# A change to a kernel

A Trainium2 kernel in raw Bass. Each change is traced through the code before it is run; then its result is given, and at the end why.

## The inputs

From the reference program:

~~~python
D_MODEL = 2048
BATCH = 1
SEQ = 512
DEPTH = 2
D_MIX = D_MODEL
BR = D_MIX // 4
CONV_A_WIDTH = 3
ATT_HEADS = 8
ATT_HEAD_DIM = BR // ATT_HEADS
DILATIONS = ((128, 1), (512, 4), (2048, 16))
BLK = 128
REL_BUCKETS = 32
REL_MAX_DIST = 2048
LRU_HEADS = 8
LRU_HEAD_DIM = BR // LRU_HEADS
CONV_C_WIDTH = 4
LRU_C = 8.0
S5_CH = 16
S5_GROUPS = BR // S5_CH
S5_STATE = 64
N_IN = 4 * BR + 4 * BR + 2 * BR + 2 * BR
ALPHA = (2 * DEPTH) ** 0.25
BETA = (8 * DEPTH) ** -0.25
LN_EPS = 1e-5
kernel_name = "hybrid_parallel_conv_dilattn_rglru_s5"
~~~

The reference program's inputs, by name, type and shape:

~~~text
x: float32 [1, 512, 2048]
c: float32 [1, 2048]
rel_bias: float32 [32, 8]
w_ada: float32 [2, 2048, 6144]
b_ada: float32 [2, 6144]
w_in: float32 [2, 2048, 6144]
conv_a: float32 [2, 3, 512]
conv_c: float32 [2, 4, 512]
conv_c_b: float32 [2, 512]
lru_wa: float32 [2, 8, 64, 64]
lru_ba: float32 [2, 512]
lru_wx: float32 [2, 8, 64, 64]
lru_bx: float32 [2, 512]
lru_lambda: float32 [2, 512]
s5_lam_re: float32 [2, 32, 64]
s5_lam_im: float32 [2, 32, 64]
s5_log_dt: float32 [2, 32]
s5_b_re: float32 [2, 32, 64, 16]
s5_b_im: float32 [2, 32, 64, 16]
s5_c_re: float32 [2, 32, 16, 64]
s5_c_im: float32 [2, 32, 16, 64]
s5_d: float32 [2, 512]
s5_w_glu: float32 [2, 512, 512]
s5_b_glu: float32 [2, 512]
w_out: float32 [2, 2048, 2048]
ln_g: float32 [2, 2048]
ln_b: float32 [2, 2048]
~~~

## The kernel

This version passes the check below. Parts that the changes do not touch are left out, as marked.

~~~python
import math
from contextlib import ExitStack
import numpy as np
import concourse.bass as bass
from concourse import mybir
F32 = mybir.dt.float32
F32R = mybir.dt.float32r
I32 = mybir.dt.int32
ALU = mybir.AluOpType
ACT = mybir.ActivationFunctionType
AX_X = mybir.AxisListType.X
P = 128
D = 2048
S = 512
DEPTH = 2
BR = D // 4
KT = D // P
CT = BR // P
ST = S // P
N_IN = 12 * BR
HEADS = 8
HD = BR // HEADS
# ... lines 23 to 26 left out
ALPHA = (2 * DEPTH) ** 0.25
# ... lines 28 to 31 left out
LRU_C = 8.0
GELU_C = math.sqrt(2 / math.pi)
UNITS = ("d_u", "c_x", "q", "k", "v", "c_g", "d_g", "a_c", "a_x", "b_g", "a_g", "a_b")
COLUMN = dict(a_b=0, a_c=1, a_x=2, a_g=3, q=4, k=5, v=6, b_g=7, c_x=8, c_g=9, d_u=10, d_g=11)
# ... lines 36 to 42 stand in the diff
OUT_K = (4, 5, 2, 3, 0, 1, 6, 7)
AHEAD_OF_GLU = 6
EARLY_K = [2 * kk + j for kk in OUT_K[:AHEAD_OF_GLU] for j in range(2)]
OP_PLACE = {2 * kk + j: 2 * i + j for i, kk in enumerate(OUT_K) for j in range(2)}
ADA_RING = 4
PRO_RING = 7
# ... lines 49 to 65 left out
    def __init__(self, sem, per=0, first=0):
        self.sem, self.per, self.first, self.local = sem, per, first, 0
    def at(self, n, step=0):
        return step * self.per + (self.first + n)
class Line:
    def __init__(self, eng):
        self.eng, self.step, self.last = eng, 0, None
    def __call__(self, ins, sig, n=1):
        ins.then_inc(sig.sem, n)
        sig.local += n
        self.last = sig
        return ins
    def settle(self):
        self.eng.wait_ge(self.last.sem, self.last.at(self.last.local, self.step))
    def enter(self, step, *sigs):
        self.step = step
        for s in sigs:
            s.local = 0
def trunk(nc, A, out):
# ... lines 85 to 87 left out
    with ExitStack() as ctx:
        def sb(name, shape, dt=F32):
            return ctx.enter_context(nc.sbuf_tensor(name, shape, dt))
        def signal(name, per=0, first=0):
            return Signal(ctx.enter_context(nc.semaphore(name)), per, first)
        op_hi = sb("op_hi", [P, KT, S], F32R)
        op_lo = sb("op_lo", [P, KT, S], F32R)
        y_t = sb("y_t", [P, KT, S])
        z = y_t[:, :, :].rearrange("p (s n) t -> p s (n t)", s=ST)
        raw = sb("raw", [P, NRAW, KH * P])
        w_hi = sb("w_hi", [P, NHL, KH * P], F32R)
        w_lo = sb("w_lo", [P, NHL, KH * P], F32R)
# ... lines 100 to 116 left out
        ident = sb("ident", [P, P])
# ... lines 118 to 129 left out
        hs = sb("hs", [P, 2, KT])
# ... lines 131 to 158 left out
        out_hi = [w_hi[:, 0, :], w_hi[:, 1, :], w_hi_x[:, 0, :], w_hi_x[:, 1, :]]
        out_lo = [w_lo[:, 0, :], w_lo[:, 1, :], w_lo_x[:, 0, :], w_lo_x[:, 1, :]]
# ... lines 161 to 165 left out
        hf = work[:, 16:18, :]
# ... lines 167 to 182 left out
        bank = [ctx.enter_context(nc.psum_tensor(f"bank{i}", [P, S], F32)) for i in range(8)]
# ... lines 184 to 198 left out
        pro_in = [signal(f"pro_in{i}") for i in range(PRO_RING)]
        pro_used = signal("pro_used")
# ... lines 201 to 203 left out
        layers = []
        for l in range(DEPTH):
            s, n = Layer(), f"_{l}"
            s.raw_in = [signal(f"raw_in{i}" + n, HALF // NRAW * 16) for i in range(NRAW)]
            s.hi_done = signal("hi_done" + n, HALF)
            s.hi_used = signal("hi_used" + n, HALF, NHL)
            s.neg_done = signal("neg_done" + n, HALF)
            s.lo_in = [signal(f"lo_in{i}" + n, HALF // NHL * 16) for i in range(NHL)]
            s.raw_used = signal("raw_used" + n, HALF, NRAW)
            s.mm_done = signal("mm_done" + n, HALF, NHL)
# ... lines 214 to 219 left out
            s.scale_sum = signal("scale_sum" + n) if l < DEPTH - 1 else None
# ... lines 221 to 235 left out
            s.ada = KT * len(ADA_CHUNKS[l])
            s.ada_in = [signal(f"ada_in{i}" + n, s.ada // ADA_RING * 16) for i in range(ADA_RING)]
            s.ada_used = signal("ada_used" + n, s.ada, ADA_RING)
            s.from_one = [s.c_done, s.p_copy, s.pv_done, s.step_end, *s.gate_used, *s.free]
# ... lines 240 to 245 stand in the diff
            s.glu_mm = signal("glu_mm" + n)
            s.glu_t = signal("glu_t" + n)
            s.diag = signal("diag" + n)
# ... lines 249 to 251 left out
            s.ln_in = signal("ln_in" + n) if l == DEPTH - 1 else None
# ... lines 253 to 257 left out
            s.xn = signal("xn" + n)
            layers.append(s)
        w_in_v = A["w_in"].rearrange("l (k p) n -> l p k n", p=P)
# ... lines 261 to 268 left out
        def unit_copied(eng, s, name, ct):
            u = UNITS.index(name)
# ... lines 271 to 273 left out
        def _(sp):
# ... lines 275 to 288 left out
            for l in range(DEPTH):
                parameters(l)
            for a in range(4 * KT):
                chunk, k = a // KT, a % KT
# ... lines 293 to 302 left out
                if a >= PRO_RING:
                    sp.wait_ge(pro_used.sem, a - PRO_RING + 1)
                sp.dma_start(pro_ring[(a - 1) % PRO_RING],
                             w_ada_v[0, k, :, 0:4 * BR * 2].rearrange("p (i n) -> p i n", i=2)
# ... lines 307 to 317 stand in the diff
                    for i, name in enumerate(("s5_b_re", "s5_b_im")):
                        src = A[name][l].rearrange("(s g) p c -> (g p) s c", g=2)
                        sp.dma_start(s5_raw[:, i, :].rearrange("p (s c) -> p s c", s=SQ),
                                     src[:, step * SQ:(step + 1) * SQ, :]).then_inc(s.s5_in.sem, 16)
# ... lines 322 to 333 left out
                def bias_loads(step):
                    if step:
                        sp.wait_ge(s.to_act.sem, s.to_act.at(2, step - 1))
                    elif l:
                        sp.wait_ge(layers[l - 1].mm_done.sem, layers[l - 1].mm_done.at(W_OUT, CT))
                    for h in range(2):
                        sp.dma_start(bias_t[:, h, :], bias_d[step * 2 + h]).then_inc(s.mix_in.sem, 16)
                def ada_load(a, step, src):
                    sp.wait_ge(s.ada_used.sem, s.ada_used.at(a + 1 - ADA_RING, step))
                    sp.dma_start(ada_in[:, a % ADA_RING, :], src).then_inc(s.ada_in[a % ADA_RING].sem, 16)
# ... lines 344 to 354 stand in the diff
                                sp.wait_ge(pro_used.sem, 4 * KT)
                            s5_loads(0)
                            lru_loads(0)
                            bias_loads(0)
                        if step < CT - 1:
# ... lines 360 to 363 left out
                        for place in range(ADA_PLACES):
                            if max(3 * place // 2 + 1, 1 + place, 2 - step) == n:
                                for a in range(place * per_place, (place + 1) * per_place):
                                    of, part = ADA_CHUNKS[l][a // KT]
                                    ada_load(a, step, w_ada_v[of, a % KT, :, step * S + part * P:(step + 1) * S + part * P])
                    if step < CT - 1:
                        s5_loads(step + 1)
                def scale_pair(pair):
                    for a in (2 * pair, 2 * pair + 1):
                        at = 16 * P + S * (a // KT)
                        ada_load(a, CT, w_ada_v[l + 1, a % KT, :, at:at + S])
                for n in range(W_OUT):
                    chunk, kk = n // 8, OUT_K[n % 8]
                    sp.wait_ge(s.raw_used.sem, s.raw_used.at(n + 1 - NRAW, CT))
                    sp.dma_start(raw[:, n % NRAW, :].rearrange("p (k n) -> p k n", k=2),
                                 w_out_v[l, :, 2 * kk:2 * kk + 2, chunk * S:(chunk + 1) * S])\
                        .then_inc(s.raw_in[n % NRAW].sem, 16)
                    for pair in range(CT * KT // 2 if l < DEPTH - 1 else 0):
                        if n == (pair if pair < 2 else PAIRS_AT[pair - 2] + NRAW):
                            scale_pair(pair)
                    if n == NRAW - 1:
                        sp.wait_ge(s.step_end.sem, s.step_end.at(0, CT))
                        sp.dma_start(w_glu, A["s5_w_glu"][l].rearrange("(k p) n -> p k n", p=P))\
                            .then_inc(s.glu_in.sem, 16)
                    if n == 10:
                        sp.wait_ge(s.op_hi.sem, 2 * KT)
                        sp.wait_ge(s.op_lo.sem, 2 * KT)
# ... lines 391 to 394 left out
                    for i, name in ((0, "ln_g"), (1, "ln_b")):
                        if l and n == 11 + i:
                            sp.wait_ge(s.gb_mm.sem, 4)
                            sp.dma_start(ln_prev[:, i, :], A[name][l - 1].partition_broadcast(P))\
                                .then_inc(s.z_in.sem, 16)
                        if l == DEPTH - 1 and n == 10 + ST + i:
# ... lines 401 to 406 stand in the diff
                else:
                    for t in range(ST):
                        sp.wait_ge(s.xn.sem, t + 1)
# ... lines 410 to 412 left out
        def _(pool):
            for sig in (*layers[0].from_one, *layers[1].from_one):
                pool.sem_inc(sig.sem, 1)
            pool.memset(ident[:, :], 0.0).then_inc(const_done.sem, 1)
# ... lines 417 to 419 left out
            pool.affine_select(out=ident[:, :], in_=ident[:, :], compare_op=ALU.not_equal, fill=1.0, base=0,
# ... lines 421 to 439 left out
            last = S - 1
            near = last - P
# ... lines 442 to 448 left out
            while d < S:
# ... lines 450 to 453 left out
                row_op(pool.tensor_copy(brow[:, 0, last - e:last - d + 1],
# ... lines 455 to 457 left out
            for l, s in enumerate(layers):
                pool.sem_inc(s.raw_used.sem, NRAW)
                def split_lo(n, step, ahead=0):
# ... lines 461 to 468 stand in the diff
                    pool.wait_ge(s.hf_done.sem, k + 1)
                    pool.tensor_tensor(op_lo[:, k, :], hf[:, k % 2, :], op_hi[:, k, :].bitcast(F32),
                                       ALU.subtract).then_inc(s.op_lo.sem, 1)
                for step in range(CT):
                    for n in range(2, HALF):
                        split_lo(n, step)
                    split_lo(0, step, 1)
                    split_lo(1, step, 1)
        @block.scalar
        def _(act):
            act.wait_ge(setup_dve.sem, 1)
            act.activation(cond[:, :], ada_b[:, 0, 48:64], ACT.Tanh, scale=0.5).then_inc(setup_act.sem, 1)
# ... lines 481 to 484 left out
            act.activation(tmp[:, 0, :, :], tmp[:, 0, :, :], ACT.Tanh, scale=0.5).then_inc(setup_act.sem, 1)
            act.activation(tmp[:, 5, :, :], tmp[:, 1, :, :], ACT.Sin, scale=TWO_PI).then_inc(setup_act.sem, 1)
            act.activation(tmp[:, 6, :, :], tmp[:, 1, :, :], ACT.Sin, scale=TWO_PI / 2).then_inc(setup_act.sem, 1)
            act.wait_ge(setup_dve.sem, 4)
            act.activation(tmp[:, 3, :, 0:4], tmp[:, 3, :, 0:4], ACT.Ln).then_inc(setup_act.sem, 1)
            act.wait_ge(setup_act.sem, 7)
            act.activation(tmp[:, 4, :, 0:4], tmp[:, 3, :, 0:4], ACT.Tanh, scale=0.5).then_inc(setup_act.sem, 1)
# ... lines 492 to 497 stand in the diff
                    act.wait_ge(slot.sem, slot.at(16 * (n // NRAW + 1), step) + ahead * slot.per)
                    act.wait_ge(s.hi_used.sem, s.hi_used.at(n + 1 - NHL, step) + ahead * HALF)
                    act.activation(w_hi[:, n % NHL, :], raw[:, n % NRAW, :], ACT.Copy).then_inc(s.hi_done.sem, 1)
                    act.wait_ge(s.mm_done.sem, s.mm_done.at(n + 1 - NHL, step) + ahead * HALF)
# ... lines 502 to 517 stand in the diff
                    def unit(name):
                        u = UNITS.index(name)
                        act.wait_ge(s.mm_done.sem, s.mm_done.at(2 * u + 2, ct))
                        return bank[u % 2][:, :], s.free[u % 2]
                    def copy(name, dst, scale=1.0):
                        ps, free = unit(name)
                        act.activation(dst, ps, ACT.Copy, scale=scale).then_inc(free.sem, 1)
                    def gate(name, i, use):
                        ps, free = unit(name)
                        act.wait_ge(s.gate_used[i].sem, s.gate_used[i].at(use, ct))
                        act.activation(gt[:, i, :], ps, ACT.Tanh, scale=0.5)
                        act.activation(gx[:, i, :], ps, ACT.Copy).then_inc(free.sem, 1)
                    def exps(h):
                        act.wait_ge(s.to_act.sem, s.to_act.at(2, ct))
                        for t in range(ST):
                            i = ST * h + t
                            e = act.activation(prob_of[h][t], prob_of[h][t], ACT.Exp, bias=soft[:, 1, i:i + 1],
                                               scale=1.0, accum_out=soft[:, 2, i:i + 1])
                        e.then_inc(s.from_act.sem, 1)
                    def p_copy(g):
# ... lines 538 to 542 left out
                        for h in range(2):
                            act.wait_ge(s.full[5 + h].sem, s.full[5 + h].at(1 + ST + g + 1, ct))
                            act.activation(p_t[h][g % 2][:, 0:n], bank[5 + h][:, 0:n], ACT.Copy).then_inc(s.p_copy.sem, 1)
                    def lru():
                        act.wait_ge(s.full[5].sem, s.full[5].at(1, ct))
                        act.wait_ge(s.full[6].sem, s.full[6].at(1, ct))
                        act.activation(lru_s[0], bank[5][:, :], ACT.Tanh, scale=0.5,
                                       bias=lru_c[:, l, bass.ds(ct + 4, 1)]).then_inc(s.free[5].sem, 1)
                        act.activation(lru_s[1], bank[6][:, :], ACT.Tanh, scale=0.5,
                                       bias=lru_c[:, l, bass.ds(ct + 8, 1)]).then_inc(s.free[6].sem, 1)
                        act.wait_ge(s.free[5].sem, s.free[5].at(1, ct))
                        act.activation(lru_s[0], lru_s[0], ACT.Tanh, scale=lru_c[:, l, bass.ds(ct, 1)],
# ... lines 555 to 557 left out
                    def rotation():
                        act.wait_ge(s.to_act.sem, s.to_act.at(1, ct))
                        act.activation(rot[:, 0, :, :], rot[:, 0, :, :], ACT.Sin, scale=TWO_PI)
                        act.activation(rot[:, 1, :, :], rot[:, 1, :, :], ACT.Sin, scale=-TWO_PI,
# ... lines 562 to 565 left out
                    for n in range(2, HALF):
# ... lines 567 to 589 left out
                        if n == 14:
                            act.wait_ge(s.full[7].sem, s.full[7].at(s.full[7].per, ct))
                            act.wait_ge(s.pv_done.sem, s.pv_done.at(0, ct))
                            act.activation(work[:, 10, :], bank[7][:, :], ACT.Copy).then_inc(s.free[7].sem, 1)
# ... lines 594 to 612 left out
                    act.activation(gel, gel, ACT.Tanh, scale=GELU_C).then_inc(s.from_act.sem, 1)
                def split_out(n):
                    slot = s.raw_in[n % NRAW]
                    act.wait_ge(slot.sem, slot.at(16 * (n // NRAW + 1), CT))
                    if slot_of(n) < NHL:
                        act.wait_ge(s.hi_used.sem, s.hi_used.at(before(n), CT))
                        act.wait_ge(s.raw_used.sem, s.raw_used.at(before(n), CT))
                    act.activation(out_hi[slot_of(n)], raw[:, n % NRAW, :], ACT.Copy).then_inc(s.hi_done.sem, 1)
                def late_op_hi(m):
                    act.wait_ge(s.d_done.sem, m + 1)
                    act.activation(op_hi[:, 12 + m, :], glu_t[:, m, :], ACT.Copy).then_inc(s.op_hi.sem, 1)
                act.wait_ge(s.mm_done.sem, s.mm_done.at(0, CT))
                for k in EARLY_K:
                    if k == 8:
                        act.wait_ge(s.gate_used[0].sem, s.gate_used[0].at(1, CT - 1))
                    if k == 4:
                        act.wait_ge(s.gate_used[0].sem, s.gate_used[0].at(2, CT - 1))
                    if k == 0:
                        act.wait_ge(s.gate_used[1].sem, s.gate_used[1].at(2, CT - 1))
                    act.activation(op_hi[:, k, :], y_t[:, k, :], ACT.Copy).then_inc(s.op_hi.sem, 1)
                for n in range(2, AHEAD_OF_GLU + NHL):
                    split_out(n)
                for m in range(4):
                    act.wait_ge(s.glu_mm.sem, m + 1)
                    act.activation(glu_t[:, m, :], bank[4 + m][:, :], ACT.Tanh, scale=0.5,
# ... lines 638 to 640 left out
                for c in range(4):
                    act.wait_ge(s.gb_mm.sem, c + 1)
                    act.activation(gate_b[:, c, :], bank[4 + c][:, :], ACT.Copy).then_inc(s.gb.sem, 1)
                    if c == 0:
                        late_op_hi(3)
# ... lines 646 to 651 stand in the diff
        @block.tensor
        def _(pe):
            def turn(out_, in_, sig):
                n = in_.shape[0]
                return pe.transpose(out_, in_, ident[0:n, 0:n]).then_inc(sig.sem, 1)
            pe.wait_ge(const_done.sem, 14)
            pe.wait_ge(row_dma.sem, 16 * 15 * DEPTH)
            for l in range(DEPTH):
# ... lines 660 to 663 left out
            for l in range(DEPTH):
# ... lines 665 to 671 left out
            def channels(s, ks):
                for k in ks:
                    if k >= 4:
                        pe.wait_ge(s.hf_done.sem, k - 3)
                    for t in range(ST):
                        mm = pe.transpose(bank[3 + k % 4][:, P * t:P * (t + 1)], z[:, t, P * k:P * (k + 1)], ident[:, :])
                    mm.then_inc(s.h_bank.sem, 1)
            pe.wait_ge(x_io.sem, 16)
            for chunk in range(4):
                channels(layers[0], range(4 * chunk, 4 * chunk + 4))
                pe.wait_ge(pro_used.sem, KT * (chunk + 1))
                for j in range(8):
                    mm = pe.matmul(bank[7][:, j:j + 1], pro_acc[chunk % 2][:, j // 4, P * (j % 4):P * (j % 4 + 1)],
# ... lines 685 to 699 stand in the diff
                        mm.then_inc(s.full[b].sem, 1)
                    def s5_turn():
                        pe.wait_ge(s.bb_done.sem, s.bb_done.at(1, ct))
                        is_free(4, 0)
                        for i in range(2):
                            pe.transpose(bank[4][:, P * i:P * (i + 1)],
                                         s5_bb[:, i, :, :, :].rearrange("p a b c -> p (a b c)"), ident[:, :])
                        for i in range(2):
                            mm = pe.transpose(bank[4][:, P * (2 + i):P * (3 + i)],
                                              s5_cc[:, i, :, :].rearrange("p a b -> p (a b)"), ident[:, :])
# ... lines 710 to 735 left out
                    def scores(t):
# ... lines 737 to 742 left out
                        for w in (slice(0, n // 2), slice(n // 2, n)):
                            for h in range(2):
                                heads = slice(64 * h, 64 * h + 64)
# ... lines 746 to 749 left out
                    def p_turn(g):
                        for h in range(2):
# ... lines 752 to 755 left out
                            for kb in TURNS[g]:
                                for t in range(kb, ST):
                                    at = TURN_AT[kb] + P * (t - kb)
                                    mm = pe.transpose(bank[5 + h][:, at:at + P], prob_of[h][t][:, P * kb:P * (kb + 1)],
                                                      ident[:, :])
                            fill(5 + h, mm)
                    def weigh(g):
# ... lines 763 to 765 left out
                        for kb in TURNS[g]:
                            n = P * (ST - kb)
                            for w in (slice(0, n // 2), slice(n // 2, n)) if kb % 2 else (slice(0, n),):
# ... lines 769 to 775 left out
                    def v_turn():
                        unit_copied(pe, s, "v", ct)
                        is_free(7, 0)
                        for t in range(ST):
                            mm = pe.transpose(bank[7][:, P * t:P * (t + 1)], v_t[:, P * t:P * (t + 1)], ident[:, :])
# ... lines 781 to 790 left out
                    between = [[] for _ in range(HALF)]
# ... lines 792 to 798 left out
                    for t, at in enumerate((9, 10, 12, 13)):
                        put(at, scores, t)
                    put(11, v_turn)
                    for g, (at_turn, at_weigh) in enumerate(((16, 18), (18, 20), (20, 22))):
# ... lines 803 to 809 stand in the diff
                        pe.wait_ge(s.hi_done.sem, s.hi_done.at(n + 1, ct))
                        o = bank[u % 2][:, :]
                        for j in range(KH):
                            k, w = half * KH + j, slice(P * j, P * (j + 1))
                            if u == 0:
                                pe.wait_ge(s.op_lo.sem, k + 1)
                            pe.matmul(o, w_hi[:, n % NHL, w], op_hi[:, k, :], start=k == 0, stop=False)
                            mm = pe.matmul(o, w_hi[:, n % NHL, w], op_lo[:, k, :], start=False, stop=False)
                        mm.then_inc(s.hi_used.sem, 1)
                        lo_ready(n, ct)
                        for j in range(KH):
                            k, w = half * KH + j, slice(P * j, P * (j + 1))
                            mm = pe.matmul(o, w_lo[:, n % NHL, w], op_hi[:, k, :], start=False, stop=k == KT - 1)
                            if j == 0:
                                mm.then_inc(s.raw_used.sem, 1)
# ... lines 825 to 830 stand in the diff
                    pe.wait_ge(s.glu_in.sem, 16)
                    pe.wait_ge(s.step_end.sem, s.step_end.at(0, CT))
                    for m in range(4):
                        for k in range(4):
# ... lines 835 to 837 left out
                def gate_rows():
                    for c in range(4):
                        pe.wait_ge(s.diag.sem, c + 1)
                        pe.wait_ge(s.glu_t.sem, c + 1)
                        pe.matmul(bank[4 + c][:, :], ones[:, :], diag[c], start=True, stop=True)\
# ... lines 843 to 848 stand in the diff
                            ready = s.op_lo if x is op_lo else s.op_hi
                            pe.wait_ge(ready.sem, KT + OP_PLACE[k] + 1)
# ... lines 851 to 857 stand in the diff
                        lo_ready(n, CT)
                    else:
                        pe.wait_ge(s.raw_used.sem, s.raw_used.at(n + 1, CT))
                for n in range(BY_TOKENS):
# ... lines 862 to 867 left out
                    pe.wait_ge(s.hi_done.sem, s.hi_done.at(n + 1, CT))
                    if n < NHL:
                        for t in range(ST):
                            out_mm(n, t, op_hi, out_hi)
                        w_lo_ready(n)
                        for t in range(ST):
                            mm = out_mm(n, t, op_hi, out_lo)
                        mm.then_inc(s.mm_done.sem, 1)
                        for t in range(ST):
                            mm = out_mm(n, t, op_lo, out_hi)
                        mm.then_inc(s.hi_used.sem, 1)
                        continue
                    for t in range(ST):
                        if c >= 2 and i == 0:
                            pe.wait_ge(s.y_used.sem, 4 * (c - 2) + t + 1)
                        out_mm(n, t, op_hi, out_hi)
                        mm = out_mm(n, t, op_lo, out_hi)
                    mm.then_inc(s.hi_used.sem, 1)
                    w_lo_ready(n)
                    for t in range(ST):
                        mm = out_mm(n, t, op_hi, out_lo)
                        if i == 7 and t < ST - 1:
                            mm.then_inc(s.y_mm.sem, 1)
                    mm.then_inc(s.mm_done.sem, 1)
                for t in range(ST):
                    for n in range(BY_TOKENS, W_OUT):
# ... lines 894 to 904 stand in the diff
                if l < DEPTH - 1:
                    pe.wait_ge(s.ada_used.sem, s.ada_used.at(4 * KT, CT))
                    pe.wait_ge(s.y_used.sem, 12)
# ... lines 908 to 912 left out
        def branch_loop(dve, l, s, line, own, tt, ts, stt, repeat):
            ADD, SUB, MUL = ALU.add, ALU.subtract, ALU.mult
            pr = {name: at for name, (at, _) in ROWS.items()}
            with dve.Fori(0, CT) as ct:
# ... lines 917 to 922 left out
                def ada(*counts):
                    for _ in range(counts[l] if counts else 0):
                        a = pieces[0]
                        pieces[0] += 1
                        chunk, k = a // KT, a % KT
# ... lines 928 to 932 left out
                        else:
                            ts(acc, src, cond[:, 0:1], MUL).then_inc(s.ada_used.sem, 1)
# ... lines 935 to 1103 left out
                dve.sem_inc(s.gate_used[0].sem, 1)
                s.gate_used[0].local += 1
                own(silu2(1, "a_g", gx[:, 1, :]), s.own)
                dve.wait_ge(s.mm_done.sem, s.mm_done.at(HALF, ct))
# ... lines 1108 to 1120 left out
        def _(dve):
# ... lines 1122 to 1125 left out
            def tt(o, a, b, op):
                return dve.tensor_tensor(o, a, b, op)
            def ts(o, a, s1, op0, s2=None, op1=None):
                if op1 is None:
                    return dve.tensor_scalar(o, a, s1, None, op0)
                return dve.tensor_scalar(o, a, s1, s2, op0, op1)
# ... lines 1132 to 1135 left out
            ADD, SUB, MUL = ALU.add, ALU.subtract, ALU.mult
# ... lines 1137 to 1139 left out
            for s in layers:
                dve.sem_inc(s.ada_used.sem, ADA_RING)
            sched = Signal(param_own.sem, 0, 0)
            own(dve.tensor_copy(j_row[:, :], j_int[:, :]), sched)
            dve.wait_ge(row_dma.sem, 16 * 15 * DEPTH)
# ... lines 1145 to 1160 left out
            def preparation():
# ... lines 1162 to 1199 left out
                own(ts(tmp[:, 4, :, 4:8], tmp[:, 4, :, 0:4], -1.0, MUL, 1.0, ADD), sched)
                own(dve.reciprocal(tmp[:, 4, :, 4:8], tmp[:, 4, :, 4:8]), sched)
                own(stt(tmp[:, 4, :, 0:4], tmp[:, 4, :, 0:4], 2.0, tmp[:, 4, :, 4:8], MUL, MUL), sched)
                own(tt(tmp[:, 4, :, 4:8], tmp[:, 2, :, 0:4], tmp[:, 4, :, 0:4], SUB), sched)
                own(ts(tmp[:, 4, :, 0:4], tmp[:, 4, :, 0:4], 1.0, ADD), sched)
# ... lines 1205 to 1208 left out
                own(ts(lru_c[:, :, 0:4], tmp[:, 3, :, 0:4], LRU_C / 4, MUL), sched)
                r = ROWS["lru_ba"][0]
                own(ts(lru_c[:, :, 4:12], par[:, :, r:r + 8], 0.5, MUL), sched)
                r = ROWS["s5_b_glu"][0]
                own(ts(glu_hb[:, :, :], par[:, :, r:r + 4], 0.5, MUL), sched)
            parameters()
            def conditioned(chunk):
                dve.wait_ge(pro_sum.sem, chunk + 1)
                w, sums = slice(4 * chunk, 4 * chunk + 4), bank[7]
                own(tt(hs[:, 1, w], sums[:, 0:4], ada_b[:, 0, w], ADD), sched)
                line(stt(hs[:, 0, w], sums[:, 4:8], 1.0, ada_b[:, 0, 16 + 4 * chunk:20 + 4 * chunk], ADD, ADD), first_hs)
            first_hs = Signal(layers[0].hs.sem, 0, 0)
            for chunk in range(4):
                acc = pro_acc[chunk % 2]
                for k in range(KT):
                    a = KT * chunk + k
# ... lines 1225 to 1228 left out
                    dve.wait_ge(pro_in[(a - 1) % PRO_RING].sem, 16 * (a // PRO_RING + 1))
                    if k:
                        dve.wait_ge(pro_used.sem, a)
                        op = stt(acc, pro_ring[(a - 1) % PRO_RING], cond[:, k:k + 1], acc, MUL, ADD)
                    else:
                        op = ts(acc, pro_ring[(a - 1) % PRO_RING], cond[:, 0:1], MUL)
                    op.then_inc(pro_used.sem, 1)
            conditioned(3)
            for l, s in enumerate(layers):
                if l:
                    pre = Signal(s.pre.sem, 0, 0)
                    g, b = ROWS["ln_g"][0], ROWS["ln_b"][0]
                    dve.wait_ge(layers[l - 1].scale_sum.sem, 1)
                    own(tt(ada_t[:, l, 16:32], bank[0][:, 0:16], ada_b[:, l, 16:32], ADD), pre)
                    own(ts(hs[:, 0, :], ada_t[:, l, 16:32], 1.0, ADD), pre)
# ... lines 1244 to 1249 stand in the diff
                post = Signal(s.post.sem, 0, 0)
                def split_lo(n):
                    dve.wait_ge(s.hi_done.sem, s.hi_done.at(n + 1, CT))
                    if slot_of(n) < NHL:
                        dve.wait_ge(s.mm_done.sem, s.mm_done.at(before(n), CT))
                    tt(out_lo[slot_of(n)], raw[:, n % NRAW, :], out_hi[slot_of(n)].bitcast(F32), SUB)\
                        .then_inc(s.raw_used.sem, 1)
                def scale_pair(pair):
                    for a in (2 * pair, 2 * pair + 1):
                        c, k, ring = a // KT, a % KT, s.ada_in[a % ADA_RING]
                        src = ada_in[:, a % ADA_RING, :]
                        dve.wait_ge(ring.sem, ring.at(16 * (a // ADA_RING + 1), CT))
                        if k:
                            dve.wait_ge(s.ada_used.sem, s.ada_used.at(a, CT))
                            stt(scale_acc[c], src, cond[:, k:k + 1], scale_acc[c], MUL, ADD).then_inc(s.ada_used.sem, 1)
                        else:
                            ts(scale_acc[c], src, cond[:, 0:1], MUL).then_inc(s.ada_used.sem, 1)
                def normed(c, t):
                    w = slice(S * c, S * (c + 1))
                    own(tt(z[:, t, w], z[:, t, w], ln_prev[:, 0, w], MUL), post)
                    own(tt(z[:, t, w], z[:, t, w], ln_prev[:, 1, w], ADD), post)
                def evict(c, t):
                    w = slice(S * c, S * (c + 1))
                    if t < ST - 1:
                        dve.wait_ge(s.y_mm.sem, 3 * c + t + 1)
                    else:
                        dve.wait_ge(s.mm_done.sem, s.mm_done.at(8 * (c + 1), CT))
# ... lines 1277 to 1282 left out
                def split_op(k):
                    dve.wait_ge(s.op_hi.sem, KT + OP_PLACE[k] + 1)
                    y = glu_t[:, k - 12, :] if k >= 12 else y_t[:, k, :]
                    tt(op_lo[:, k, :], y, op_hi[:, k, :].bitcast(F32), SUB).then_inc(s.op_lo.sem, 1)
                def gate_diag(c):
                    tt(diag[c].rearrange("p (a b) -> p a b", a=4),
                       ident[:, :].unsqueeze(1).to_broadcast([P, 4, P]),
# ... lines 1290 to 1296 left out
                for i in range(NHL):
                    dve.wait_ge(s.lo_in[i].sem, s.lo_in[i].at(16, CT))
                    dve.sem_inc(s.raw_used.sem, 1)
# ... lines 1300 to 1338 left out
                for t in range(ST):
# ... lines 1340 to 1347 left out
                    norm.then_inc(s.xn.sem, 1)
                dve.wait_ge(s.xn.sem, ST)
# ... lines 1350 to 1364 left out
~~~

## The check

Each version is built for the chip and then run in the instruction-level simulator with its race detector on. The run must end, and the outputs must be finite and agree with the reference within bounds. A version can fail by a data race, a semaphore race, a deadlock, NaN or inf, wrong values, a read of memory that it has not written, or a refusal by the build. The simulator fills memory that was never written with NaN and refuses most reads of bytes that still belong to an earlier tile.

## Change 1, to the kernel above

~~~diff
--- before.py
+++ after.py
@@ -36,7 +36,7 @@
 HALF = 2 * len(UNITS)
 KH = KT // 2
 NRAW, NHL = 3, 2
-FIRST_SPLIT = (12, 12)
+FIRST_SPLIT = 12
 W_OUT = 32
 BY_TOKENS = 28
 PAIRS_AT = [n for n in range(2, 26) for _ in range(2 if 9 <= n <= 12 or 21 <= n <= 24 else 1)]
@@ -240,6 +240,7 @@
             s.h_bank = signal("h_bank" + n)
             s.hs = signal("hs" + n)
             s.hf_done = signal("hf_done" + n)
+            s.hf_odd = signal("hf_odd" + n) if l else None
             s.op_hi = signal("op_hi_done" + n)
             s.op_lo = signal("op_lo_done" + n)
             s.glu_in = signal("glu_in" + n)
@@ -307,11 +308,14 @@
                              [:, :, chunk * S:(chunk + 1) * S]).then_inc(pro_in[(a - 1) % PRO_RING].sem, 16)
             sp.wait_ge(bias_done.sem, HEADS)
             sp.dma_start(bias_d.rearrange("h p t -> p h t"), work[:, 8:16, :]).then_inc(bias_io.sem, 16)
+            def raw_load(l, step, n):
+                s, at = layers[l], step * P + COLUMN[UNITS[n // 2]] * BR
+                sp.wait_ge(s.raw_used.sem, s.raw_used.at(n + 1 - NRAW, step))
+                sp.dma_start(raw[:, n % NRAW, :].rearrange("p (k n) -> p k n", k=KH),
+                             w_in_v[l, :, (n % 2) * KH:(n % 2 + 1) * KH, at:at + P])\
+                    .then_inc(s.raw_in[n % NRAW].sem, 16)
+            sp.wait_ge(pro_used.sem, 4 * KT - PRO_RING + NRAW)
             for l, s in enumerate(layers):
-                if l == 0:
-                    sp.wait_ge(pro_used.sem, 4 * KT - PRO_RING + NRAW)
-                else:
-                    sp.wait_ge(layers[l - 1].raw_used.sem, layers[l - 1].raw_used.at(W_OUT, CT))
                 def s5_loads(step):
                     if step:
                         sp.wait_ge(s.c_done.sem, s.c_done.at(SQ, step - 1))
@@ -344,11 +348,8 @@
                 per_place = len(ADA_CHUNKS[l])
                 for step in range(CT):
                     for n in range(HALF):
-                        at = step * P + COLUMN[UNITS[n // 2]] * BR
-                        sp.wait_ge(s.raw_used.sem, s.raw_used.at(n + 1 - NRAW, step))
-                        sp.dma_start(raw[:, n % NRAW, :].rearrange("p (k n) -> p k n", k=KH),
-                                     w_in_v[l, :, (n % 2) * KH:(n % 2 + 1) * KH, at:at + P])\
-                            .then_inc(s.raw_in[n % NRAW].sem, 16)
+                        if l == 0 or step or n >= NRAW:
+                            raw_load(l, step, n)
                         if step == 0 and n == NRAW - 1:
                             if l == 0:
                                 sp.wait_ge(bias_io.sem, 16 * 10)
@@ -401,6 +402,9 @@
                             sp.dma_start(ln_last[i], A[name][l].partition_broadcast(P))\
                                 .then_inc(s.ln_in.sem, 16)
                 if l < DEPTH - 1:
+                    sp.wait_ge(s.raw_used.sem, s.raw_used.at(W_OUT, CT))
+                    for n in range(NRAW):
+                        raw_load(l + 1, 0, n)
                     for t in range(ST):
                         sp.wait_ge(s.xn.sem, t + 1)
                         sp.dma_start(xn_v[:, t, :], z[:, t, :]).then_inc(x_io.sem, 16)
@@ -461,8 +465,11 @@
                     pool.wait_ge(s.neg_done.sem, s.neg_done.at(n + 1, step) + ahead * HALF)
                     pool.dma_start(w_lo[:, n % NHL, :], raw[:, n % NRAW, :], accum_op=ALU.add)\
                         .then_inc(s.lo_in[n % NHL].sem, 16)
-                for k in range(KT):
-                    if k == FIRST_SPLIT[l]:
+                if l:
+                    split_lo(0, 0)
+                    split_lo(1, 0)
+                for k in range(0 if l else KT):
+                    if k == FIRST_SPLIT:
                         split_lo(0, 0)
                         split_lo(1, 0)
                     pool.wait_ge(s.op_hi.sem, k + 1)
@@ -492,6 +499,14 @@
             for h in range(HEADS):
                 act.wait_ge(bias_mm.sem, h + 1)
                 act.activation(work[:, 8 + h, :], bank[3 + h % 4][:, :], ACT.Copy).then_inc(bias_done.sem, 1)
+            def first_splits(s):
+                for n in range(NHL):
+                    act.wait_ge(s.raw_in[n].sem, 16)
+                    act.wait_ge(s.hi_used.sem, NHL)
+                    act.activation(w_hi[:, n, :], raw[:, n, :], ACT.Copy).then_inc(s.hi_done.sem, 1)
+                for n in range(NHL):
+                    act.wait_ge(s.mm_done.sem, NHL)
+                    act.activation(w_lo[:, n, :], raw[:, n, :], ACT.Copy, scale=-1.0).then_inc(s.neg_done.sem, 1)
             for l, s in enumerate(layers):
                 def split_hi(n, step, ahead=0):
                     slot = s.raw_in[n % NRAW]
@@ -502,16 +517,18 @@
                     act.activation(w_lo[:, n % NHL, :], raw[:, n % NRAW, :], ACT.Copy, scale=-1.0)\
                         .then_inc(s.neg_done.sem, 1)
                 for k in range(KT):
-                    if k == FIRST_SPLIT[l]:
+                    if l == 0 and k == FIRST_SPLIT:
                         split_hi(0, 0)
                         split_hi(1, 0)
                     act.wait_ge(s.h_bank.sem, k + 1)
                     act.wait_ge(s.hs.sem, 1 if l else k // 4 + 1)
-                    if k >= 2:
-                        act.wait_ge(s.op_lo.sem, k - 1)
                     scale, shift = hs[:, 0, k:k + 1], hs[:, 1, k:k + 1]
                     act.activation(op_hi[:, k, :], bank[3 + k % 4][:, :], ACT.Identity, scale=scale, bias=shift)\
                         .then_inc(s.op_hi.sem, 1)
+                    if l and k % 2:
+                        continue
+                    if k >= 2:
+                        act.wait_ge(s.op_lo.sem, k - 1)
                     act.activation(hf[:, k % 2, :], bank[3 + k % 4][:, :], ACT.Identity, scale=scale, bias=shift)\
                         .then_inc(s.hf_done.sem, 1)
                 with act.Fori(0, CT) as ct:
@@ -646,6 +663,8 @@
                 for n in range(AHEAD_OF_GLU + NHL, W_OUT):
                     split_out(n)
                 for t in range(ST):
+                    if l < DEPTH - 1 and t == ST - 1:
+                        first_splits(layers[l + 1])
                     act.wait_ge(s.var.sem, t + 1)
                     act.activation(mv[:, t, 2:3], mv[:, t, 1:2], ACT.Sqrt, bias=consts[:, 1:2], scale=1.0)\
                         .then_inc(s.std.sem, 1)
@@ -685,15 +704,46 @@
                                    ones[:, 0:1], start=True, stop=True)
                 mm.then_inc(pro_sum.sem, 1)
             for l, s in enumerate(layers):
-                pe.sem_inc(s.mm_done.sem, NHL)
-                pe.sem_inc(s.hi_used.sem, NHL)
-                if l:
-                    pe.wait_ge(layers[l - 1].xn.sem, ST)
-                    channels(s, range(KT))
+                if l == 0:
+                    pe.sem_inc(s.mm_done.sem, NHL)
+                    pe.sem_inc(s.hi_used.sem, NHL)
                 def lo_ready(n, step):
                     slot = s.lo_in[n % NHL]
                     pe.wait_ge(slot.sem, slot.at(16 * (n // NHL + 1), step))
-                with pe.Fori(0, CT) as ct:
+                def channel(k):
+                    if k >= 4:
+                        pe.wait_ge(s.op_hi.sem, k - 3)
+                        if k % 2:
+                            pe.wait_ge(s.hf_odd.sem, (k - 5) // 2 + 1)
+                        else:
+                            pe.wait_ge(s.hf_done.sem, (k - 4) // 2 + 1)
+                    for t in range(ST):
+                        mm = pe.transpose(bank[3 + k % 4][:, P * t:P * (t + 1)], z[:, t, P * k:P * (k + 1)], ident[:, :])
+                    mm.then_inc(s.h_bank.sem, 1)
+                def first_unit():
+                    pe.wait_ge(layers[l - 1].xn.sem, ST)
+                    for k in range(4):
+                        channel(k)
+                    pe.wait_ge(s.hi_done.sem, s.hi_done.at(2))
+                    for k in range(KT):
+                        n, j = k // KH, k % KH
+                        w = slice(P * j, P * (j + 1))
+                        pe.wait_ge(s.op_hi.sem, k + 1)
+                        pe.matmul(bank[0][:, :], w_hi[:, n, w], op_hi[:, k, :], start=k == 0, stop=False)
+                        if j == 0:
+                            lo_ready(n, 0)
+                        if k + 4 < KT:
+                            channel(k + 4)
+                        pe.wait_ge(s.op_lo.sem, k + 1)
+                        mm = pe.matmul(bank[0][:, :], w_hi[:, n, w], op_lo[:, k, :], start=False, stop=False)
+                        if j == KH - 1:
+                            mm.then_inc(s.hi_used.sem, 1)
+                        mm = pe.matmul(bank[0][:, :], w_lo[:, n, w], op_hi[:, k, :], start=False, stop=k == KT - 1)
+                        if j == 0:
+                            mm.then_inc(s.raw_used.sem, 1)
+                        if j == KH - 1:
+                            mm.then_inc(s.mm_done.sem, 1)
+                def step(ct, begun=False):
                     def is_free(b, use):
                         pe.wait_ge(s.free[b].sem, s.free[b].at(use, ct))
                     def fill(b, mm):
@@ -803,7 +853,9 @@
                         put(at_weigh, weigh, g)
                         put(at_turn, p_turn, g)
                     put(HALF - 1, ada_sum)
-                    for n in range(HALF):
+                    if begun:
+                        first_unit()
+                    for n in range(2 if begun else 0, HALF):
                         u, half = n // 2, n % 2
                         if half == 0:
                             is_free(u % 2, u // 2)
@@ -825,6 +877,10 @@
                         mm.then_inc(s.mm_done.sem, 1)
                         for part in between[n]:
                             part()
+                if l:
+                    step(0, True)
+                with pe.Fori(1 if l else 0, CT) as ct:
+                    step(ct)
                 for b in range(4):
                     pe.wait_ge(s.free[b].sem, s.free[b].at(0, CT))
                 def glu():
@@ -843,6 +899,7 @@
                             .then_inc(s.gb_mm.sem, 1)
                 def out_mm(n, t, x, w):
                     c, i = n // 8, n % 8
+                    last = W_OUT - 2 if c == 3 and t == ST - 1 else 8 * c + 7
                     for j in range(2):
                         k = 2 * OUT_K[i] + j
                         if c == 0 and t == 0:
@@ -851,7 +908,7 @@
                         mm = pe.matmul(bank[4 * (c % 2) + t][:, :], x[:, k, P * t:P * (t + 1)],
                                        w[slot_of(n)][:, S * j:S * (j + 1)],
                                        start=i == 0 and j == 0 and x is op_hi and w is out_hi,
-                                       stop=i == 7 and j == 1 and w is out_lo)
+                                       stop=n == last and j == 1 and w is out_lo)
                     return mm
                 def w_lo_ready(n):
                     if n < NHL:
@@ -894,11 +951,15 @@
                         if t == 0:
                             pe.wait_ge(s.hi_done.sem, s.hi_done.at(n + 1, CT))
                         out_mm(n, t, op_hi, out_hi)
-                        out_mm(n, t, op_lo, out_hi)
-                    for n in range(BY_TOKENS, W_OUT):
+                        mm = out_mm(n, t, op_lo, out_hi)
+                    if l < DEPTH - 1 and t == ST - 1:
+                        mm.then_inc(layers[l + 1].hi_used.sem, NHL)
+                    for n in (28, 31, 29, 30) if t == ST - 1 else range(BY_TOKENS, W_OUT):
                         if t == 0:
                             pe.wait_ge(s.raw_used.sem, s.raw_used.at(n + 1, CT))
                         mm = out_mm(n, t, op_hi, out_lo)
+                        if l < DEPTH - 1 and t == ST - 1 and n == W_OUT - 1:
+                            mm.then_inc(layers[l + 1].mm_done.sem, NHL)
                     if t < ST - 1:
                         mm.then_inc(s.y_mm.sem, 1)
                 mm.then_inc(s.mm_done.sem, W_OUT - BY_TOKENS)
@@ -1244,6 +1305,19 @@
                     own(tt(hs[:, 1, :], par[:, l - 1, b:b + 16], hs[:, 0, :], MUL), pre)
                     own(tt(hs[:, 1, :], hs[:, 1, :], ada_t[:, l, 0:16], ADD), pre)
                     tt(hs[:, 0, :], par[:, l - 1, g:g + 16], hs[:, 0, :], MUL).then_inc(s.hs.sem, 1)
+                    dve.wait_ge(s.hs.sem, 1)
+                    for k in range(KT):
+                        if k % 2:
+                            dve.wait_ge(s.op_hi.sem, k + 1)
+                            if k > 1:
+                                dve.wait_ge(s.op_lo.sem, k - 1)
+                            ts(hf[:, 1, :], bank[3 + k % 4][:, :], hs[:, 0, k:k + 1], MUL, hs[:, 1, k:k + 1], ADD)\
+                                .then_inc(s.hf_odd.sem, 1)
+                            dve.wait_ge(s.hf_odd.sem, k // 2 + 1)
+                        else:
+                            dve.wait_ge(s.hf_done.sem, k // 2 + 1)
+                        dve.wait_ge(s.op_hi.sem, k + 1)
+                        tt(op_lo[:, k, :], hf[:, k % 2, :], op_hi[:, k, :].bitcast(F32), SUB).then_inc(s.op_lo.sem, 1)
                 dve.wait_ge(s.op_lo.sem, KT)
                 dve.wait_ge(s.op_hi.sem, KT)
                 branch_loop(dve, l, s, line, own, tt, ts, stt, repeat)
~~~

### Trace

1. The diff, in order.
 - `FIRST_SPLIT` becomes the scalar 12.
 - New signal `hf_odd`, layer 1 only.
 - SP: `raw_load` is factored out. Layer 1's loads n=0..2 move ahead of the `xn` stores, behind `raw_used.at(W_OUT, CT)` of layer 0.
 - Pool: layer 1 drops its 16 `op_lo` subtractions and does `split_lo(0,0)`, `split_lo(1,0)` at once.
 - ACT: `first_splits` writes `w_hi`/`w_lo` slots 0 and 1 for layer 1 before layer 0's last `var` wait. In layer 1, `hf` is written for even k only.
 - PE: layer 1's initial `mm_done`/`hi_used` credits come from layer 0's matmuls. `channel`/`first_unit` interleave transposes (banks 3..6) with unit 0 (bank 0). `step(0, True)` is peeled and Fori starts at 1. `stop` and the last token's low order (28,31,29,30) change.
 - DVE: computes odd `hf` from PSUM and all `op_lo` in layer 1.

2. Can SP reload `raw` too early? `raw_used.at(32, CT)` = 4·24+3+32 = 131. In W_OUT, DVE's `split_lo` increments after its subtraction reads `raw`, and that subtraction waited for `hi_done`, so ACT's read is also over. The layer 1 wait inside `raw_load` is `at(n-2, 0)` = 1, 2, 3, met by Pool's `sem_inc(s.raw_used.sem, NRAW)`. Pool reaches it after layer 0's last `split_lo(1, step, 1)`, long before. PE's first layer 1 `raw_used` increment needs the loads n=0 and n=1, and its two increments in `first_unit` alone stay below 3, so no other increment can meet these waits. In the l=1 loop n=0..2 are skipped: no double load.

3. Does `first_splits` overwrite live weights? ACT waits `raw_in` 16, then `hi_used` ≥ 2, whose only source so far is the last `out_mm(31, 3, op_lo, out_hi)` matmul. Every high read of all tokens precedes it, and the Trainium skill's TensorE page says matmuls complete in program order. DVE's reads of `out_hi` are ordered through `raw_used` → SP → `raw_in`. Closed for `w_hi`.

4. For `w_lo`, `mm_done` ≥ 2 comes from n=31 at t=3, after 28 and 31 but before 29 and 30. Are 29 and 30 outside slots 0 and 1? `slot_of` is left out. The printed code says something: `split_out` and `split_lo` wait for a previous user only when `slot_of(n) < NHL`, so each extra slot is used without a reuse wait, that is, once. Four blocks 28..31 are live together, needing four distinct slots, so two of them sit in the extra ones. The order 28,31,29,30 fits 29 and 30 being those two, but the mapping is not printed. No conflict shown.

5. Accumulation flags. For c=3, t=3, `last` = 30; the final call is n=30, `out_lo`, j=1: stop. For t<3 `last` = 31, and for c<3 it is 8c+7, as i==7 was. At t=3 n=31 no longer stops mid-group. The final `mm` (n=30) carries +4 on layer 0's `mm_done`; n=31's carries +2 on layer 1's. t=3 has no `y_mm`. The t=3 low reads need no new wait, since t=0 waited `raw_used` for 28..31.

6. Deadlock at the ACT insertion? ACT waits for PE's token 3 matmuls; they need weights already split (all `split_out` calls precede) and `y_used`, which DVE gives at earlier evictions. Tokens 0..2 of `var`/`std` are served first. DVE's t=3 statistics need `mm_done`, not ACT. SP's loads sit before its `xn` waits. No cycle.

7. Layer 1 channels. PE waits `xn` ≥ 4, transposes k=0..3 into banks 3..6, waits `hi_done.at(2)` = 2. At k=0 it needs `op_hi` 1, multiplies, `lo_ready(0,0)` needs 16 from Pool's DMA, which needs `neg_done` 1, already given. `channel(4)` into bank 3 needs `op_hi` 1 and `hf_done` 1: both ACT reads of bank 3 over. `channel(5)` into bank 4 needs `op_hi` 2 and `hf_odd` (0)//2+1 = 1: DVE's read over. k=15: `op_hi` 12 and `hf_odd` 6, where k=11 is the sixth odd. Right.

8. Do ACT and DVE collide in a PSUM bank? At odd k DVE waits `op_hi` ≥ k+1, so ACT has left bank 3+k%4; ACT then `continue`s to another bank. PE cannot refill that bank before `hf_odd`. The PSUM page's rule about two engines in one bank is honoured.

9. `hf` slots. Even k=2: ACT waits `op_lo` ≥ 1, so k=0's read is done. k=14: `op_lo` ≥ 13, counting k=0..12. DVE odd k=3 waits `op_lo` ≥ 2, covering k=1. After `ts` it waits `hf_odd` ≥ k//2+1 (k=1: 1; k=15: 8), so its own read-after-write is signalled. Even k waits `hf_done` ≥ k//2+1. `hs` is waited before use. `ts` has one PSUM tensor input and fp32 pointer scalars into SBUF: legal. Rounding of multiply then add against ACT's version differs only at fp32 level.

10. Bank 0 loses `is_free(0, 0)`. The layer 1 `free` already holds Pool's 1, so that wait gave no order. DVE's read of the scale sum in bank 0 precedes `hs`, which precedes `op_hi` 1, which PE waits on before its first matmul. Layer 0's chunk 2 evictions precede too. Transposes in the open group go to other banks.

11. `first_unit` counts: `hi_used` and `mm_done` +1 at k=7 and 15, `raw_used` +1 at k=0 and 8 after `lo_ready(n)`: two each, matching n=0,1. After k=15 PE has seen `op_lo` 16, so every channel bank is free, bank 4 for `s5_turn` among them. Fori from 1 gives ct·per offsets consistent with the peeled ct=0.

12. `between[0]` and `between[1]` are not run when `begun`. The printed `put` calls start at 9; lines 792 to 798 are left out, so no lost part is shown. A part needing unit 0 or 1 cannot sit there, since unit 0 completes only after n=1.

13. DVE's `branch_loop` still waits `op_lo` and `op_hi` KT, so `z` and `work` are not overwritten early. SP's s5, lru and bias loads now follow the `xn` waits, no earlier than before.

14. Every printed count matches and each cross-engine hand-off has a wait. The riskiest new access is ACT's write of `w_lo` slots 0 and 1 while PE still reads blocks 29 and 30. It is held by `mm_done` ≥ NHL and the 28,31,29,30 order, with the slot map unseen. The forecast is a pass.

Verdict before the run: it passes the check (chance of passing: 79 in 100).

### Result

The version passed the check. It also gave the right result on a Trainium2 chip.

## Why change 1 passed

A near version failed with a data race:

~~~text
PsumBankConflict: PSUM bank conflict (core 0): DVE READ(bank4) and the earlier Activation READ(bank4) both use PSUM bank 4, partitions 0-31, and nothing orders them: the earlier instruction is Activation instruction #469 and engine DVE is only synchronized with Activation instructions through #468.
Prior Instruction I-2584 : ACT Activation wait:S[hs_1]>=1 out=[dt.float32r@op_hi_set+512:[[8192, 128], [1, 512]]] in=[dt.float32@bank4_set:[[512, 128], [1, 512]], dt.float32@hs_set+17:[[32, 128], [1, 1]], dt.float32@hs_set+1:[[32, 128], [1, 1]], 0] func=ActivationFunctionType.Identity  update:S[op_hi_done_1]++1
[cut]
~~~

From that version to this one:

~~~diff
--- before.py
+++ after.py
@@ -1309,5 +1309,7 @@
                     for k in range(KT):
                         if k % 2:
-                            dve.wait_ge(s.h_bank.sem, k + 1)
+                            dve.wait_ge(s.op_hi.sem, k + 1)
+                            if k > 1:
+                                dve.wait_ge(s.op_lo.sem, k - 1)
                             ts(hf[:, 1, :], bank[3 + k % 4][:, :], hs[:, 0, k:k + 1], MUL, hs[:, 1, k:k + 1], ADD)\
                                 .then_inc(s.hf_odd.sem, 1)
~~~

The easiest break was two engines reading one PSUM bank. In layer 1, for odd k, ACT reads `bank[3 + k % 4]` to write `op_hi`, and DVE reads the same bank to write `hf[:, 1, :]`. The PSUM page states the rule: two engines must not use one bank and quadrant at once, reads against reads included.

The near version had DVE wait on `s.h_bank`, which only shows that PE had filled the bank. Its message fits k=1: ACT writes `op_hi_set+512`, uses `hs_set+17` and `hs_set+1`, and reads bank 4 (3 + 1). DVE was ordered only through ACT #468, while this read is #469.

The passing line `dve.wait_ge(s.op_hi.sem, k + 1)` waits for the increment attached to that very instruction. ACT then skips its `hf` read through `if l and k % 2: continue`, and PE refills the bank only after `hf_odd`.

The added `op_lo` wait, at k - 1, orders DVE's rewrite of `hf[:, 1, :]` after its subtraction for k - 2. The message does not concern that pair, and no run of a version lacking only that wait is shown.

The trace in hindsight. Step 8 decided it: it named ACT and DVE in one bank and the `op_hi` wait that closes it. Step 9 closed the `hf` reuse with the right counts.

Step 12 is false in "A part needing unit 0 or 1 cannot sit there". `between[n]` runs after block n, so a part in `between[1]` would follow unit 0's completion; the left-out `put` lines alone tell whether one exists.

Step 4's slot map is an inference, since `slot_of` is left out, and step 14 leans on it. Step 10 rests partly on the unprinted setup of `free`. The simulator pass settles both for the checker, and shows that skipping `between[0]` and `between[1]` does no harm there; the chip result was also right.

To carry over. When part of a PSUM evacuation moves from one engine to another while the first still reads the same bank, check that the second waits on the first reader's completion, not just on the matmul or transpose that filled the bank.
